# A change to a kernel

A Trainium2 kernel in raw Bass. Each change is traced through the code before it is run; then its result is given, and at the end why.

## The inputs

From the reference program:

~~~python
D_MODEL = 1024
BATCH = 1
SEQ = 512
DEPTH = 1
CHUNK = 64
N_MEM = 256
HEAD_DIM = 64
D_MIX = D_MODEL
FOX_HEADS = D_MIX // 2 // HEAD_DIM
CHK_HEADS = D_MIX // 2 // HEAD_DIM
D_FOX = FOX_HEADS * HEAD_DIM
D_CHK = CHK_HEADS * HEAD_DIM
LEFT_CHUNKS = 8
BAND = (LEFT_CHUNKS + 1) * CHUNK
MAX_REL = 128
N_REL = 2 * MAX_REL + 1
Q_BLOCK = 128
MEM_HEADS = 4
MEM_HEAD_DIM = D_MODEL // MEM_HEADS
D_FF = 4 * D_MODEL
EPS = 1e-6
D_IN = 3 * D_FOX + FOX_HEADS + 3 * D_CHK
D_MIX_2 = D_MODEL
ATT_HEADS = 8
ATT_KV_HEADS = 2
ATT_HEAD_DIM = 64
WINDOW = 128
ATT_BLOCK = 128
GLA_HEADS = 4
GLA_DK = 64
GLA_DV = 128
GLA_GATE_RANK = 16
GLA_TAU = 16.0
GLA_CHUNK = 64
PEER_HEADS = 8
PEER_QDIM = 256
N_KEYS = 128
N_EXPERTS = N_KEYS * N_KEYS
PEER_TOPK = 16
PEER_BLOCK = 128
NORM_EPS = 1e-6
ATT_Q_W = ATT_HEADS * ATT_HEAD_DIM
ATT_KV_W = ATT_KV_HEADS * ATT_HEAD_DIM
GLA_QK_W = GLA_HEADS * GLA_DK
GLA_V_W = GLA_HEADS * GLA_DV
IN_WIDTH = sum(IN_SIZES)
_drawn_inputs = setup_inputs
def setup_inputs(seed=0):
    out = dict(first_inputs(seed))
    for name, value in second_inputs(seed + 1).items():
        if name != "x":
            out[name + "_2"] = value
    return out
def setup_inputs(seed=0):
    import zlib
    import numpy as np
    out = dict(_drawn_inputs(seed))
    spreads = {}
    factors = {'b_ada_2': 6.126,
     'norm1_w_2': 8.0,
     'attn_sinks_2': 8.0,
     'gla_gate_bias_2': 8.0,
     'gla_norm_w_2': 8.0,
     'norm2_w_2': 8.0,
     'peer_wq_2': 7.655,
     'peer_subkeys_2': 7.643,
     'peer_u_2': 8.0,
     'peer_v_2': 7.606,
     'final_norm_w_2': 2.736}
    for name, (base, spread) in spreads.items():
        noise = np.random.default_rng([zlib.crc32(name.encode()), seed]).standard_normal(out[name].shape)
        drawn = base * np.exp(spread * noise) if base else spread * noise
        out[name] = __import__('jax').numpy.asarray(drawn.astype(out[name].dtype))
    for name, factor in factors.items():
        out[name] = (out[name] * factor).astype(out[name].dtype)
    return out
~~~

## The kernel

This version passes the check below. Parts that the changes do not touch are left out, as marked.

~~~python
import math
from contextlib import ExitStack
import numpy as np
import concourse.bass as bass
from concourse import mybir
F32 = mybir.dt.float32
F32R = mybir.dt.float32r
BF16 = mybir.dt.bfloat16
U32 = mybir.dt.uint32
ALU = mybir.AluOpType
ACT = mybir.ActivationFunctionType
AX = mybir.AxisListType
# ... lines 13 to 15 left out
D = 1024
KT = D // P
# ... lines 18 to 29 left out
MEM_HD = D // MEM_HEADS
FF_T = 4 * D // P // 2
# ... lines 32 to 39 left out
PEER_HEADS = 8
TOPK = 16
SLOTS = PEER_HEADS * TOPK
# ... lines 43 to 46 left out
RING = 8
TURNS = SLOTS // RING
LAG = 88
AHEAD = SLOTS - LAG
EARLY = 2 * RING
# ... lines 52 to 66 left out
def late(*event):
    return G_OUT2 + LATE.index(event)
# ... lines 69 to 85 left out
def build(nc, A, out):
    ctx = ExitStack()
    with ctx:
        def sb(name, shape, dt=F32):
            return ctx.enter_context(nc.sbuf_tensor(name, shape, dt))
        def sem(name):
            return ctx.enter_context(nc.semaphore(name))
        pair = [ctx.enter_context(nc.psum_tensor(f"bank{2 * i}_{2 * i + 1}", [P, 2 * COLS], F32)) for i in range(4)]
        bank = [pair[i // 2][:, i % 2 * COLS:(i % 2 + 1) * COLS] for i in range(8)]
        X = sb("x_res", [P, NB, D])
        XN = sb("x_norm", [P, NB, D])
# ... lines 97 to 102 left out
        GATE = sb("gate_rows", [P, 2, D])
        levelmask = sb("level_masks", [P, 8, P])
        FINROW = sb("final_gain_row", [P, D])
        WS, = below(("weights_split", [P, W_SLOTS, KT * COLS], F32R))
        W = sb("weights", [P, W_SLOTS, KT * COLS])
# ... lines 108 to 110 left out
        AREA = sb("area", [P, 16384])
        SCR = sb("scratch", [P, 4096])
        GROW = sb("gain_row", [P, D])
# ... lines 114 to 150 left out
        MX, memT = area(0, 2048, b=D), area(2048, 2048, b=MEM)
        mkT, mv, mqT = area(4096, 2048, b=MEM), area(6144, 2048, b=D), area(8192, 4096, b=TOK)
# ... lines 153 to 189 left out
            return bank[g % 2] if woven_proj(g) else bank[g % 4]
        def level_scores(n):
            return pair[n % 3].rearrange("p (i c) -> p i c", i=GLA_HEADS)[:, :, 0:P]
        def cross_scores(i):
            return level_scores((0, 1, 2, 0, 2, 1)[i])
        def value_bank(b):
            return bank[(6, 7, 4, 5)[b]]
        ada = SCR[:, 0:3072].rearrange("p (a b) -> p a b", b=D)
        crow = SCR[:, 3072:4096]
        diag = [GROW[:], SCR[:, 3072:4096]]
        def level_half(t, l, half):
            m = GLA_HALVES[l]
            return t.rearrange("p j (g r) -> p j g r", r=2 * m)[:, :, :, half * m:(half + 1) * m]
        def level_place(h):
            return 2 * (h % 2) + h // 2
        fade = [atto[:, 2 * i:2 * i + 2, :] for i in range(3)] + [XN[:, 2 * i:2 * i + 2, COLS:D] for i in range(2)]
        fade += [SCR[:, 1024 * i:1024 * (i + 1)].rearrange("p (j t) -> p j t", j=2) for i in range(3)] + [fade[2]]
        masked = SCR[:, 2048:4096].rearrange("p (a b) -> p a b", b=COLS)
        gq2 = HT[:, 0:4, :].rearrange("p (a j) t -> p a j t", a=2)
        gk2 = HT[:, 4:8, :].rearrange("p (a j) t -> p a j t", a=2)
        def scr(lo, n, dt=None, **dims):
            v = SCR[:, lo:lo + n]
            v = v.bitcast(dt) if dt else v
            return v.rearrange("p (a b) -> p a b", **dims) if dims else v
        topv, topi = scr(0, 256, b=TOPK), scr(256, 256, U32, b=TOPK)
        topf, bestv = scr(512, 64, b=TOPK), scr(576, 128, b=TOPK)
        bestp, bestf, eid = scr(704, 32, U32, b=TOPK), scr(736, 32, b=TOPK), scr(768, 32, b=TOPK)
        gates, expert = [scr(lo, 128, b=TOPK) for lo in (800, 1872)], scr(928, 256, U32, b=SLOTS)
        hid, wgt = scr(1184, 128), scr(1312, 128)
        gsum, ginv = scr(1448, 8), scr(1456, 8)
        iota = scr(1480, CAND)
        cand, candl, cande = (scr(1536 + 2 * CAND * i, 2 * CAND, b=CAND) for i in range(3))
        uring = [W[:, 2 * (k // 4), D * (k % 4):D * (k % 4 + 1)] for k in range(RING)]
        vring = [AREA[:, lo:lo + D] for lo in (1536, 2560, 4096, 5120, 6144, 7168, 8192, 9216)]
        onehot = [t[:, 0:TOPK * CAND].rearrange("p (k c) -> p k c", c=CAND)
                  for t in (levelmask[:].rearrange("p a b -> p (a b)"), SCR[:, 2048:3072])]
        token, acc = [pair[(2, 1, 0, 2)[b]] for b in range(NB)], [pair[(0, 2, 1, 0)[b]] for b in range(NB)]
        rowsum = SCR[:, 3072:4096]
        twin = [AREA[:, lo:lo + 2 * D] for lo in (10240, 12288, 14336)] + [W[:, 1, 0:2 * D]]
        twin += [W[:, i, lo:lo + 2 * D] for i in (0, 2) for lo in (0, 2 * D)]
        wdiag = GROW[:, 0:4 * P].rearrange("p (a b) -> p a b", b=P)
        early = [XN[:, 0, :], GROW[:], FINROW[:], rowsum]
        def up_slot(b, r):
            return early[r % RING] if b == 0 and r < EARLY and r % RING < 4 else uring[r % RING]
        rows_in_order = [(0, r) for r in range(AHEAD)]
        for r in range(0, LAG, 2):
            rows_in_order += [(0, AHEAD + r), (0, AHEAD + r + 1)]
            if r > 0:
                rows_in_order += [(1, r - 2), (1, r - 1)]
        rows_in_order += [(1, r) for r in range(LAG - 2, SLOTS)] + [(b, r) for b in (2, 3) for r in range(SLOTS)]
        place = {row: n for n, row in enumerate(rows_in_order)}
        assert len(place) == NB * SLOTS
        def dots(b, r):
            return SLOTS * (b - 1) + r + 1
        def landings(b, r):
            return 16 * ((SLOTS * max(b - 1, 0) + r) // RING + 1)
        x_landed = [sem(f"x_landed{b}") for b in range(NB)]
        consts_landed, c_landed, rows_landed = map(sem, ("consts_landed", "c_landed", "rows_landed"))
        row1_landed, row2_landed, row3_landed, mem_landed, mem_squared, sub_landed = map(sem, ("row1_landed", "row2_landed", "row3_landed", "mem_landed", "mem_squared", "sub_landed"))
        w_landed = [sem(f"w_landed{i}") for i in range(W_SLOTS)]
        ada_landed = [sem(f"ada_landed{i}") for i in range(3)]
        rel_landed = [sem(f"rel_landed{i}") for i in range(4)]
        u_landed, v_landed = ([sem(f"{t}_landed{i}") for i in range(RING)] for t in "uv")
        out_landed = sem("out_landed")
        w_used, ada_used, masks_ready, c_ready = map(sem, ("w_used", "ada_used", "masks_ready", "c_ready"))
        w_split_v, w_split, f_split, ident_ready, level_ready = map(sem, ("w_split_v", "w_split", "f_split", "ident_ready", "level_ready"))
        rstd_ready = sem("rstd_ready")
        scaled, squared, ff_added = map(sem, ("scaled", "squared", "ff_added"))
        ss_ready, xn_ready, tp_done, ht_ready = map(sem, ("ss_ready", "xn_ready", "tp_done", "ht_ready"))
        proj_done, proj_out = sem("proj_done"), sem("proj_out")
        post_ready, x_ready = sem("post_ready"), sem("x_ready")
        f_done, f_log = map(sem, ("f_done", "f_log"))
        diag_ready, gate_done, gate_ready = map(sem, ("diag_ready", "gate_done", "gate_ready"))
        head_ready, sc_done, mx_ready, p_ready = map(sem, ("head_ready", "sc_done", "mx_ready", "p_ready"))
        pt_done, pt_ready, pv_done, y_done = map(sem, ("pt_done", "pt_ready", "pv_done", "y_done"))
        z_done, z_log, decay_ready = map(sem, ("z_done", "z_log", "decay_ready"))
        fade_in, fade_out, gq_ready, gk_ready = map(sem, ("fade_in", "fade_out", "gq_ready", "gk_ready"))
        ga_done, ga_masked, ga_copied, ga_out = map(sem, ("ga_done", "ga_masked", "ga_copied", "ga_out"))
        go_done, go_sq, go_ss, go_rms, go_ready = map(sem, ("go_done", "go_sq", "go_ss", "go_rms", "go_ready"))
        gg_ready = sem("gg_ready")
# ... lines 270 to 276 stand in the diff
        hid_ready, hid_gelu, wgt_ready = map(sem, ("hid_ready", "hid_gelu", "wgt_ready"))
        wdiag_ready = sem("wdiag_ready")
        fin_x, fin_rms, fin_ready = map(sem, ("fin_x", "fin_rms", "fin_ready"))
        eps_ready = sem("eps_ready")
        act_step, dve_step, pool_step = sem("act_step"), sem("dve_step"), sem("pool_step")
        block = ctx.enter_context(nc.Block())
        def columns(name, first, step=1):
            src = A[name].rearrange("i p c -> p i c")
            return [src[:, first:first + step + 1:step, lo:lo + KT * HALF // 2] for lo in (0, KT * HALF // 2)]
        chunks = [A["w_in"][i] for i in range(4)] + columns("w_in", 4) + [A["w_in"][i] for i in range(6, 10)] + columns("w_in", 10)
        chunks += [A["w_mk"][0], A["w_mk"][1]] + columns("w_out", 0) + columns("w_out", 2) + [A["w_mk"][2], A["w_mk"][3]]
        chunks += [A["w_mv"][i] for i in range(4)] + [A["w_mq"][i] for i in range(4)] + columns("w_mo", 0) + columns("w_mo", 2)
        for r in range(2):
            chunks += [A["w_ff1"][8 * r + i] for i in range(8)]
            for n in range(2):
                chunks += columns("w_ff2", 8 * n + 2 * r, 4) + columns("w_ff2", 8 * n + 2 * r + 1, 4)
        chunks += columns("w_in_2", 6) + [A["w_in_2"][i] for i in (0, 1, 5, 2, 3, 4)] + columns("w_in_2", 8)
        chunks += [A["w_out_2"][i] for i in range(2)]
        assert len(chunks) == C_END
        splits = [c for c in range(C_OUT2) if c not in C_MK and not C_MV <= c < C_MQ]
        by_vector = [C_IN + i for i in (3, 5, 7, 9, 11)] + [C_MQ + 1, C_MQ + 3, C_MO + 3] + list(range(C_FF1 + 3, C_IN2))
        by_vector += [C_IN2 + i for i in (3, 4, 5, 8)]
        by_pool = [c for c in splits if c not in by_vector]
        def split_parts(c):
            s = c % W_SLOTS
            return W[:, s, 0:KT * HALF], WS[:, s, KT * HALF:2 * KT * HALF], WS[:, s, 0:KT * HALF]
        by_feature, by_token = [2, 2], [0, 4]
        ends = (by_feature * 2 + by_token) * 2 + by_feature + by_token * 2 + by_feature + [0, 2] * 2 + by_feature * 2
        ends += by_token * 2 + (by_feature * 4 + [0, 0, 0, 4] * 2) * 2 + by_token + by_feature + [1, 5] + by_feature + by_token
        assert len(ends) == C_OUT2 and sum(ends) == G_OUT2
        def used(c):
            if ends[c]:
                return proj_done, sum(ends[:c + 1])
            return w_used, ends[:c + 1].count(0)
        @block.sync
        def _(sp):
            for b in range(NB):
                sp.dma_start(X[:, b, :], A["x"][b]).then_inc(x_landed[b], 16)
            sp.dma_start(gcol[:], A["gain_cols"]).then_inc(consts_landed, 16)
            sp.dma_start(bfcol[:], A["b_fgt"]).then_inc(consts_landed, 16)
            sp.dma_start(wf, A["w_fgt"]).then_inc(consts_landed, 16)
            sp.dma_start(bada[:], A["b_ada"]).then_inc(consts_landed, 16)
            sp.dma_start(gbcol[:], A["gla_gate_bias"]).then_inc(consts_landed, 16)
            sp.dma_start(up[:], A["gla_gate_up"]).then_inc(consts_landed, 16)
            sp.dma_start(sinks[:], A["sinks"].partition_broadcast(P)).then_inc(consts_landed, 16)
            rows = 0
            for c in range(C_END):
                if c >= W_SLOTS:
                    sp.wait_ge(*used(c - W_SLOTS))
                shape = chunks[c].shape
                to = W[:, c % W_SLOTS, 0:math.prod(shape[1:])]
                if len(shape) == 3:
                    to = to.rearrange("p (i c) -> p i c", c=shape[-1])
                sp.dma_start(to, chunks[c]).then_inc(w_landed[c % W_SLOTS], 16)
                if c == C_FF1:
                    sp.dma_start(crow, A["c"].partition_broadcast(P)).then_inc(c_landed, 16)
                for r in range(rows, min(48, 2 * (c - C_FF1 - 2))):
                    if r >= 3:
                        sp.wait_ge(ada_used, r - 2)
                    sp.dma_start(ada[:, r % 3, :], A["w_ada"][r]).then_inc(ada_landed[r % 3], 16)
                    rows = r + 1
                if c == C_IN + 5:
                    sp.dma_start(GROW[:], A["gain_rows"][0].partition_broadcast(P)).then_inc(rows_landed, 16)
                    for i in range(4):
                        sp.dma_start(NWROW[:, i * P:(i + 1) * P], A["gla_norm"].partition_broadcast(P)).then_inc(rows_landed, 16)
                if c == C_OUT:
                    sp.wait_ge(sc_done, 2 * S_CHK)
                    sp.dma_start(MX, A["mem"]).then_inc(mem_landed, 16)
                if c in (C_OUT - 2, C_OUT):
                    for h in range(4) if c < C_OUT else range(4, HEADS):
# ... lines 347 to 350 left out
                        sp.dma_start(relb[:, h % 4, :], bass.AP(A["rel"].tensor, h * REL_W, [[1, P], [1, TOK]])).then_inc(rel_landed[h % 4], 16)
                if c == C_MO:
                    sp.wait_ge(x_ready, NB)
                    sp.dma_start(GROW[:], A["gain_rows"][1].partition_broadcast(P)).then_inc(row1_landed, 16)
                if c == C_FF1 + 8:
                    sp.wait_ge(x_ready, 2 * NB)
                    sp.dma_start(GROW[:], A["gain_rows"][2].partition_broadcast(P)).then_inc(row2_landed, 16)
            sp.wait_ge(proj_done, G_OUT2)
            sp.dma_start(subT, A["subkeys"]).then_inc(sub_landed, 16)
            sp.wait_ge(gq_ready, len(GLA_HALVES))
            sp.wait_ge(ga_done, NB * 8)
            sp.dma_start(wq[:, 0, :], A["w_pq"][0]).then_inc(wq_landed[0], 16)
            sp.wait_ge(go_done, NB)
            sp.wait_ge(go_ready, 2)
            sp.dma_start(wq[:, 1, :], A["w_pq"][1]).then_inc(wq_landed[1], 16)
            sp.wait_ge(go_ready, NB)
            for i in range(2, 4):
                sp.dma_start(wq[:, i, :], A["w_pq"][i]).then_inc(wq_landed[i], 16)
            sp.wait_ge(u_free[2], EARLY // RING)
            sp.dma_start(FINROW[:], A["gain_rows"][3].partition_broadcast(P)).then_inc(row3_landed, 16)
# ... lines 371 to 379 left out
        def _(pool):
# ... lines 381 to 423 left out
                g = levelmask[:, n + 1, :].rearrange("p (g r) -> p g r", r=2 * m)
                G = P // (2 * m)
                link(pool.affine_select(g, g, [[0, G], [1, 2 * m]], ALU.is_ge, 0.0, -m, 0))
                link(pool.affine_select(g, g, [[-2 * m, G], [0, 2 * m]], ALU.is_ge, 0.0, 0, 1))
                link(pool.affine_select(g, g, [[2 * m, G], [0, 2 * m]], ALU.is_ge, 0.0, m - 1, -1))
            pool.sem_inc(level_ready, 1)
            def keys(l):
                pool.wait_ge(fade_out, l + 1)
                if l >= 2:
                    pool.wait_ge(ga_done, NB * l)
                to, raw, fades = (level_half(t, l, 0) for t in (gk2[:, l % 2], gkT, fade[l]))
                if l < 2:
                    ins = pool.tensor_tensor(gk2[:, l], gkT, fade[l], ALU.mult)
                else:
                    ins = pool.tensor_tensor(to, raw, fades, ALU.mult)
                ins.then_inc(gk_ready, 1)
            for l in range(len(GLA_HALVES)):
                keys(l)
            pool.wait_ge(y_done, S_END)
            pool.wait_ge(go_ready, NB)
            pool.iota(iota, [[1, CAND]], 0, 0, allow_small_or_imprecise_dtypes=True).then_inc(claimed, 1)
            def up_row(r):
                k, turn = r % RING, r // RING
                if r % (SLOTS // QUARTERS) == 0:
                    pool.wait_ge(expert_ready, r // (SLOTS // QUARTERS) + 1)
                if r == 4:
                    pool.wait_ge(proj_done, late("out", NB - 1, 0) + 1)
                if r == EARLY:
                    pool.wait_ge(proj_done, late("out", NB - 1, 1) + 1)
                if turn > 0:
                    pool.wait_ge(u_free[k], turn)
                index = bass.IndirectOffsetOnAxis(ap=expert[:, 0, r:r + 1], axis=0)
                pool.indirect_dma_start(up_slot(0, r), None, A["peer_u"], index).then_inc(u_landed[k], 16)
            def down_row(r):
                k = r % RING
                if r in (0, 2, 6):
                    pool.wait_ge(proj_done, late("query", 1, (3, 7, 11)[(0, 2, 6).index(r)]) + 1)
                if r >= RING:
                    pool.wait_ge(row_summed, place[0, r - RING] + 1)
                index = bass.IndirectOffsetOnAxis(ap=expert[:, 0, r:r + 1], axis=0)
                pool.indirect_dma_start(vring[k], None, A["peer_v"], index).then_inc(v_landed[k], 16)
            def both_rows(b, r):
                k = r % RING
                if r % (SLOTS // QUARTERS) == 0:
                    pool.wait_ge(expert_ready, QUARTERS * b + r // (SLOTS // QUARTERS) + 1)
                if b == 1 and r == 0:
                    pool.wait_ge(proj_done, late("query", 1, 15) + 1)
                elif b == 1 and r == 3:
                    pool.wait_ge(sub_done, QUARTERS)
                elif b == 1 and 4 <= r < RING:
                    for i in range(2):
                        pool.wait_ge(u_free[2 * (r - 4) + i], TURNS)
                elif (b, r) >= (1, RING):
# ... lines 477 to 483 stand in the diff
                up_row(r)
            for r in range(LAG):
                down_row(AHEAD + r)
                both_rows(1, r)
            for r in range(LAG, SLOTS):
                both_rows(1, r)
            for b in (2, 3):
                for r in range(SLOTS):
                    both_rows(b, r)
        @block.scalar
        def _(act):
            steps = [0]
            def link(ins):
                steps[0] += 1
                ins.then_inc(act_step, 1)
                act.wait_ge(act_step, steps[0])
            def root(i, width):
                act.activation(ssq[:, i:i + 1], ssq[:, i:i + 1], ACT.Sqrt, scale=1.0 / width, bias=epsc[:]).then_inc(ss_ready, 1)
            def normed(n, b):
                i = STATS[n] + b
                act.wait_ge(rstd_ready, NB * NORMED.index(n) + b + 1 - 2 * (n > N_FF))
                act.activation(XN[:, b, :], X[:, b, :], ACT.Copy, scale=rstd[:, i:i + 1]).then_inc(xn_ready, 1)
            def squares(n, b):
                if n == N_MIX:
                    act.wait_ge(x_landed[b], 16)
                else:
                    done = {N_MEMPRE: 0, N_FF: 1, N_ATT2: 2, N_PEER: 3}[n]
                    act.wait_ge(x_ready, NB * done + b + 1)
                i = STATS[n] + b
                link(act.activation(XN[:, b, :], X[:, b, :], ACT.Square, accum_out=ssq[:, i:i + 1]))
                root(i, D)
            def transposed(n, scale, bias=None):
                for k in range(KT):
                    j = KT * n + k
                    act.wait_ge(tp_done, j + 1)
                    src, high = bank[4 + j % 4][:], HTH[:, k, :]
                    if bias is not None:
                        ins = act.activation(src, src, ACT.Identity, scale=scale[:, k:k + 1], bias=bias[:, k:k + 1])
                    elif scale is not None:
                        ins = act.activation(high, src, ACT.Copy, scale=scale[:, k:k + 1])
                    else:
                        ins = act.copy(high, src)
                    ins.then_inc(scaled, 1)
            def pair_scaled(p):
                for k in range(KT):
                    j = KT * (N_FF + p) + k
                    act.wait_ge(tp_done, j + 1)
                    act.activation(HTH[:, k, 2 * P * p:2 * P * (p + 1)], bank[4 + j % 4][:, 0:2 * P], ACT.Copy,
                                   scale=gcol[:, GC_FF, k:k + 1]).then_inc(scaled, 1)
            def turned(n, b, scale, bias):
                for i in range(2):
                    act.wait_ge(tp_done, KT * (n + 1) + 2 * b + i + 1)
# ... lines 536 to 543 left out
            def evac_post(s, first, following):
                for half in range(2):
                    for b in range(NB):
# ... lines 547 to 558 left out
                        if half == 1:
                            act.wait_ge(proj_out, g + 1)
                            link(act.activation(t, t, ACT.Identity, bias=psq[:, s, b, 0:1]))
                            act.activation(t, t, ACT.Sqrt, scale=1.0 / D, bias=epsc[:]).then_inc(post_ready, 1)
# ... lines 563 to 621 left out
            def chunk_projections(s):
# ... lines 623 to 633 left out
                if s in (S_CHK + 11, S_CHK + 12):
# ... lines 635 to 637 left out
                    act.activation(AREA[:, 2048 + D * b:2048 + D * (b + 1)], MX[:, b, :], ACT.Square,
                                   accum_out=ssq[:, i:i + 1]).then_inc(mem_squared, 1)
            def squares_y(b, half):
# ... lines 641 to 643 left out
                if half == 1:
                    link(ins)
                    root(i, D // 2)
            attention(S_FOX, S_MEM, chunk_projections)
            act.wait_ge(mem_squared, MB)
            for i in range(MB):
                root(STATS[N_MEM] + i, D)
            for i in range(NB):
                root(STATS[N_Y][0] + i, D // 2)
# ... lines 653 to 811 left out
            def weighted_diagonals(b, r):
                if r % (SLOTS // QUARTERS) == 0:
                    act.wait_ge(gates_ready, QUARTERS * b + r // (SLOTS // QUARTERS) + 1)
# ... lines 815 to 823 left out
            def sum_out(b):
                act.wait_ge(row_summed, place[b, SLOTS - 1] + 1)
# ... lines 826 to 829 left out
            def final_squares(b):
# ... lines 831 to 833 left out
                act.activation(ssq[:, i:i + 1], ssq[:, i:i + 1], ACT.Sqrt, scale=1.0 / D, bias=epsc[:]).then_inc(fin_rms, 1)
            def final_halves():
                b, i = NB - 1, 30 + NB - 1
                for half in range(2):
# ... lines 838 to 840 left out
                    if half == 0:
                        link(act.activation(ssq[:, i:i + 1], ssq[:, i:i + 1], ACT.Identity, scale=1.0 / D, bias=epsc[:]))
                act.activation(ssq[:, i:i + 1], ssq[:, i + 1:i + 2], ACT.Sqrt, scale=1.0 / D, bias=ssq[:, i:i + 1]).then_inc(fin_rms, 1)
# ... lines 844 to 862 left out
            evac(late("out", 1, 1), XN[:, 1, COLS:D])
            evac(late("out", 2, 1), XN[:, 2, COLS:D])
            squares(N_PEER, 1)
            evac(late("out", 3, 1), XN[:, 3, COLS:D])
# ... lines 867 to 877 left out
            for k in range(4):
                act.wait_ge(u_free[k], EARLY // RING)
# ... lines 880 to 922 left out
        def _(pe):
# ... lines 924 to 935 left out
            def arrived(c):
                if c in by_vector:
                    pe.wait_ge(w_split_v, by_vector.index(c) + 1)
                else:
                    pe.wait_ge(w_split, by_pool.index(c) + 1)
# ... lines 941 to 1239 left out
                ki, qi = crossing[i]
                l = 8 if i < 2 else 9
                pe.wait_ge(gq_ready, l)
                pe.wait_ge(gk_ready, l)
                if i < 3:
                    level_free(8 * NB - 3 + (i + 1) % 3)
                else:
                    pe.wait_ge(ga_out, NB + (1, 3, 2)[i - 3])
                for h in range(GLA_HEADS):
                    k, q = part(gk2[:, (l - 1) % 2], gq2[:, (l - 1) % 2], ki, qi, h)
                    ins = pe.matmul(cross_scores(i)[:, level_place(h), :], k, q, start=True, stop=True)
                ins.then_inc(ga_done, 1)
            def mixed_values(b):
                for h in range(GLA_HEADS):
                    for j in range(b + 1):
                        a = attd[:, b, :] if j == b else atto[:, crossing.index((j, b)), :]
                        at = level_place(h)
                        ins = pe.matmul(value_bank(b)[:, h * P:(h + 1) * P], a[:, at * P:(at + 1) * P],
                                        gv[:, j, h * GLA_DV:(h + 1) * GLA_DV], start=(j == 0), stop=(j == b))
                ins.then_inc(go_done, 1)
            pe.wait_ge(gate_ready, 4)
            pe.wait_ge(ga_masked, (MASKED_DVE - 1) * NB)
            pe.wait_ge(ga_copied, NB + 1)
            mixed_values(0)
            for i in range(4):
                cross(i)
            pe.wait_ge(ga_out, NB + 1)
            mixed_values(1)
            def key_scores(b, q):
                pe.wait_ge(sub_landed, 16)
                pe.wait_ge(proj_out, late("query", min(b, 1), 4 * q + 3) + 1)
                if QUARTERS * b + q >= 2:
                    pe.wait_ge(top_done, QUARTERS * b + q - 1)
                for s in range(4):
                    ins = pe.matmul(bank[6 + q % 2][:, s * P:(s + 1) * P], query_T(b, 4 * q + s), subT[:, 4 * q + s, :],
                                    start=True, stop=True)
                ins.then_inc(sub_done, 1)
            def token_rows(b):
                if b == 0:
                    pe.wait_ge(go_ready, NB)
                if b >= 2:
                    pe.wait_ge(acc_out, 2 * (b - 1))
                for k in range(KT):
                    ins = pe.transpose(token[b][:, k * P:(k + 1) * P], HT[:, k, b * P:(b + 1) * P], ident[:])
                ins.then_inc(token_ready, 1)
            def add_row(b, r):
                if b == 1 and r == 0:
                    pe.wait_ge(u_free[RING - 1], TURNS)
                if b > 1 and r == 0:
                    pe.wait_ge(dotted, dots(b - 1, SLOTS - 1))
                n = place[b, r]
                pe.wait_ge(wdiag_ready, n + 1)
                if b == 0:
# ... lines 1293 to 1299 stand in the diff
                    ins = pe.matmul(acc[b][:, cols], wdiag[:, n % 4, :], row[:, cols], start=(r == 0), stop=(r == SLOTS - 1))
                ins.then_inc(row_summed, 1)
            def ahead_of_row(b, r):
                if (b, r) == (0, 32):
                    token_rows(1)
                    key_scores(1, 2)
                if (b, r) == (0, 56):
                    key_scores(1, 3)
                if b > 1 and r == 4:
                    key_scores(b, 3)
                if 1 <= b < NB - 1:
                    if r in (48, 64):
                        key_scores(b + 1, (r - 48) // 16)
                    if r == 104:
                        token_rows(b + 1)
                    if r == 112:
                        key_scores(b + 1, 2)
            def group(kind, b, i):
                g = late(kind, b, i)
                if kind == "mixed":
                    pe.wait_ge(go_ready, b + 1)
                    ps = begin(g)
                    for j in range(4):
                        ins = pe.transpose(ps[:, j * P:(j + 1) * P], XN[:, b, (4 * i + j) * P:(4 * i + j + 1) * P], ident[:])
                    ins.then_inc(proj_done, 1)
                elif kind == "out":
                    pe.wait_ge(proj_out, late("mixed", b, 1) + 1)
                    plain_tok(C_OUT2 + i, HT, b, begin(g)[:]).then_inc(proj_done, 1)
                elif kind == "turn":
                    pe.wait_ge(xn_ready, BLOCKS[N_PEER] + b + 1)
                    ps = begin(g)
                    for j in range(4):
                        ins = pe.transpose(ps[:, j * P:(j + 1) * P], XN[:, b, (4 * i + j) * P:(4 * i + j + 1) * P], ident[:])
                    ins.then_inc(proj_done, 1)
                else:
                    pe.wait_ge(wq_landed[i // 4], 16)
                    pe.wait_ge(proj_out, late("turn", NB - 1 if b else 0, 1) + 1)
                    ps, tokens = begin(g), slice(P, TOK) if b else slice(0, P)
                    for k in range(KT):
                        at = k * COLS + (i % 4) * P
                        ins = pe.matmul(ps[:, 0:tokens.stop - tokens.start], wq[:, i // 4, at:at + P], HT[:, k, tokens],
                                        start=(k == 0), stop=(k == KT - 1))
                    ins.then_inc(proj_done, 1)
                    if b == 0 and i % 4 == 3:
                        key_scores(0, i // 4)
                    if b == 0 and i == 7:
                        token_rows(0)
            pe.wait_ge(ga_out, NB + 2)
            group("mixed", 0, 0)
            group("mixed", 0, 1)
            cross(4)
            pe.wait_ge(ga_out, NB + 4)
            group("out", 0, 0)
# ... lines 1353 to 1367 left out
        def _(dve):
# ... lines 1369 to 1389 left out
            def split_T(n, scale=None):
                for k in range(KT):
                    dve.wait_ge(scaled, KT * SCALED.index(n) + k + 1)
# ... lines 1393 to 1403 left out
            def split_pair(p):
                for k in range(KT):
                    j = KT * (N_FF + p) + k
                    dve.wait_ge(scaled, KT * (SCALED.index(N_FF) + p) + k + 1)
# ... lines 1408 to 1415 left out
            def split_turned(b):
                for i in range(2):
                    dve.wait_ge(scaled, KT * (SCALED.index(N_ATT2) + 1) + 2 * b + i + 1)
# ... lines 1419 to 1665 left out
                return ins
            def sums(dst, first, second):
                off = 0
                for a0, na, nb in CAND_PARTS:
                    for h in range(2) if na > 1 else (slice(0, 2),):
                        if na > 1:
                            shape = [P, na, nb]
                            to = dst[:, h, off:off + na * nb].rearrange("p (a b) -> p a b", b=nb)
                            ins = dve.tensor_tensor(to, first[:, h, a0:a0 + na, None].broadcast_to(shape),
                                                    second[:, h, None, 0:nb].broadcast_to(shape), ALU.add)
                        else:
                            ins = dve.tensor_tensor(dst[:, :, off:off + nb], second[:, :, 0:nb],
                                                    first[:, :, a0:a0 + 1].broadcast_to([P, 2, nb]), ALU.add)
                    off += na * nb
                return ins
            halves_v = topv.rearrange("p (h s) k -> p s h k", s=2)
            halves_i = topf.rearrange("p (h s) k -> p s h k", s=2)
            def pick(b, q, step):
                ls, hs = slice(4 * q, 4 * q + 4), slice(2 * q, 2 * q + 2)
                if step == 0:
                    dve.wait_ge(sub_done, QUARTERS * b + q + 1)
                    link(best_half(topv[:, ls, :], topi[:, ls, :], lambda i: bank[6 + q % 2][:, i * P:(i + 1) * P], left, 4))
                elif step == 1:
                    other_half(topv[:, ls, :], topi[:, ls, :], left, 4).then_inc(top_done, 1)
                    dve.wait_ge(top_done, QUARTERS * b + q + 1)
                elif step == 2:
                    sums(cand, halves_v[:, 0, hs], halves_v[:, 1, hs])
                    link(dve.tensor_copy(topf, topi[:, ls, :]))
                    link(dve.tensor_scalar(halves_i[:, 0], halves_i[:, 0], float(N_KEYS), None, ALU.mult))
                    link(sums(cande, halves_i[:, 0], halves_i[:, 1]))
                    link(best_half(bestv[:, hs, :], bestp, lambda i: cand[:, i, :], candl, 2))
                    link(other_half(bestv[:, hs, :], bestp, candl, 2))
                    link(dve.tensor_copy(bestf, bestp))
                else:
                    if b == 2:
                        dve.wait_ge(row_summed, place[0, (SLOTS // QUARTERS) * (q + 1) - 1] + 1)
                    shape = [P, TOPK, CAND]
                    for i in range(2):
                        ins = dve.tensor_tensor(onehot[i], iota[:, None, :].broadcast_to(shape),
                                                bestf[:, i, :, None].broadcast_to(shape), ALU.is_equal)
                    link(ins)
                    for i in range(2):
                        ins = dve.tensor_tensor(onehot[i], onehot[i], cande[:, i, None, :].broadcast_to(shape), ALU.mult)
                    link(ins)
                    for i in range(2):
                        ins = dve.tensor_reduce(eid[:, i, :], onehot[i], AX.X, ALU.add)
                    link(ins)
                    dve.tensor_copy(expert[:, b % 2, 2 * TOPK * q:2 * TOPK * (q + 1)].rearrange("p (h k) -> p h k", k=TOPK),
                                    eid).then_inc(expert_ready, 1)
                    dve.tensor_tensor(gates[b % 2][:, hs], bestv[:, hs], bestv[:, hs, 0:1].broadcast_to([P, 2, TOPK]), ALU.subtract).then_inc(gate_in, 1)
            def hidden(b, r):
                k = r % RING
                if b == 0:
# ... lines 1719 to 1725 stand in the diff
            def head_done(h):
                dve.wait_ge(u_free[RING - 1], 2 * h + 2)
                dve.sem_inc(hid_ready, 1)
            def normalise(b, q):
                dve.wait_ge(gate_exp, QUARTERS * b + q + 1)
                g = gates[b % 2][:, 2 * q:2 * q + 2, :]
                link(dve.tensor_reduce(gsum[:, 0:2], g, AX.X, ALU.add))
                link(dve.reciprocal(ginv[:, 0:2], gsum[:, 0:2]))
                dve.tensor_tensor(g, g, ginv[:, 0:2, None].broadcast_to([P, 2, TOPK]), ALU.mult).then_inc(gates_ready, 1)
            def weights(h):
                dve.wait_ge(hid_gelu, h + 1)
                cols = slice(TOPK * h, TOPK * (h + 1))
                dve.tensor_tensor(wgt[:, cols], hid[:, cols], gates[0][:, h, :], ALU.mult).then_inc(wgt_ready, 1)
            def add_experts(b):
                dve.wait_ge(acc_out, 2 * b + 2)
                link(dve.tensor_tensor(rowsum, rowsum, GATE[:, 1, :], ALU.mult))
                dve.tensor_tensor(X[:, b, :], X[:, b, :], rowsum, ALU.add).then_inc(fin_x, 1)
            def final_norm(b):
                dve.wait_ge(row3_landed, 16)
                dve.wait_ge(fin_rms, b + 1)
                link(dve.reciprocal(rstd[:, 30 + b:31 + b], ssq[:, 30 + b:31 + b]))
                dve.scalar_tensor_tensor(out=X[:, b, :], in0=X[:, b, :], scalar=rstd[:, 30 + b:31 + b], in1=FINROW[:],
                                         op0=ALU.mult, op1=ALU.mult).then_inc(fin_ready, 1)
            dve.wait_ge(claimed, 1)
            def between(b, r):
                if b == 0:
                    if r == 0:
                        for step in range(4):
                            pick(0, 1, step)
                    if r in (8, 12, 14):
                        add_mixed((8, 12, 14).index(r) + 1)
                    if r in (13, 16, 20):
                        reciprocal_root(N_PEER, (13, 16, 20).index(r) + 1)
                    if r in (24, 30, 36, 42):
                        pick(0, 2, (24, 30, 36, 42).index(r))
                    if r in (56, 64, 68, 74):
                        pick(0, 3, (56, 64, 68, 74).index(r))
                    if r in (60, 66, 84, 92):
                        normalise(0, (60, 66, 84, 92).index(r))
                    if r in (80, 82, 92, 94):
                        weights((80, 82, 92, 94).index(r))
                else:
                    if r in (4, 10, 15, 20):
                        pick(b, 2, (4, 10, 15, 20).index(r))
                    if r in (26, 32, 37, 42):
                        pick(b, 3, (26, 32, 37, 42).index(r))
                    if r in (22, 46, 70):
                        normalise(b, (22, 46, 70).index(r) + 1)
                    if b == 1 and r in (2, 18):
                        weights(r // 16 + 6)
                    if b == 1 and r == 1:
                        head_done(PEER_HEADS - 1)
                    if r == (104 if b == 1 else 52):
# ... lines 1779 to 1786 left out
                if b + 1 < NB:
                    if r in (88, 94, 99, 104):
                        pick(b + 1, 0, (88, 94, 99, 104).index(r))
                    if r in (110, 116, 120, 125):
                        pick(b + 1, 1, (110, 116, 120, 125).index(r))
# ... lines 1792 to 1796 left out
            for b in range(NB):
                dve.wait_ge(token_ready, b + 1)
                for r in range(SLOTS):
                    between(b, r)
                    hidden(b, r)
            dve.wait_ge(row_summed, NB * SLOTS)
            for half in range(2):
                cols = slice(half * COLS, (half + 1) * COLS)
                link(dve.tensor_tensor(rowsum[:, cols], acc[NB - 1][:, cols], GATE[:, 1, cols], ALU.mult))
                dve.tensor_tensor(X[:, NB - 1, cols], X[:, NB - 1, cols], rowsum[:, cols], ALU.add).then_inc(fin_x, 1)
            i = 30 + NB - 1
            dve.wait_ge(row3_landed, 16)
            dve.wait_ge(fin_rms, NB)
            link(dve.reciprocal(rstd[:, i:i + 1], ssq[:, i:i + 1]))
            for half in range(2):
                cols = slice(half * COLS, (half + 1) * COLS)
                dve.scalar_tensor_tensor(out=X[:, NB - 1, cols], in0=X[:, NB - 1, cols], scalar=rstd[:, i:i + 1], in1=FINROW[:, cols],
                                         op0=ALU.mult, op1=ALU.mult).then_inc(fin_ready, 1)
def pack(w, cols=HALF):
    k, n = w.shape
    return w.reshape(k // D, KT, P, n // cols, cols).transpose(3, 0, 2, 1, 4).reshape(-1, P, KT * cols)
def column(v, width=P):
    return v.reshape(-1, width).T
def layouts(i):
    w_in, w_in_2 = i["w_in"][0], i["w_in_2"][0]
    nf = HEADS * HD
    a = {}
    a["x"] = i["x"][0].reshape(NB, P, D)
    a["mem"] = i["mem"][0].reshape(MB, P, D).transpose(1, 0, 2)
    a["c"] = i["c_2"]
    main = np.concatenate([w_in[:, :3 * nf], w_in[:, 3 * nf + HEADS:]], axis=1)
    a["w_in"] = pack(main)
    f = np.zeros((D, 72), np.float32)
    bf = np.zeros((P, 1), np.float32)
    for part in range(3):
        f[:, 32 * part:32 * part + HEADS] = w_in[:, 3 * nf:3 * nf + HEADS]
        bf[32 * part:32 * part + HEADS, 0] = i["b_fgt"][0]
    a["w_fgt"] = f.reshape(KT, P, 72).transpose(1, 0, 2).reshape(P, -1)
    a["b_fgt"] = bf
    for n in ("w_out", "w_mk", "w_mv", "w_mq", "w_mo", "w_ff1", "w_ff2"):
        a[n] = pack(i[n][0])
    a["w_out_2"] = pack(i["w_out_2"][0], COLS)
    a["w_pq"] = pack(i["peer_wq_2"][0], COLS)
    aq = w_in_2[:, :512].reshape(D, 2, 4, HD).transpose(0, 2, 1, 3).reshape(D, 512)
    ak, av, gq, gk, gv, gg, glr = np.split(w_in_2[:, 512:], np.cumsum([128, 128, 256, 256, 512, 512]), axis=1)
    third = np.concatenate([gk, glr, np.zeros((D, 512 - 256 - GLA_RANK), np.float32)], axis=1)
    a["w_in_2"] = pack(np.concatenate([aq, ak, av, gq, third, gv, gg], axis=1))
    rel = np.clip(np.arange(REL_W) - (P - 1), -MAX_REL, MAX_REL) + MAX_REL
    a["rel"] = i["rel_bias"][0][:, rel]
    a["gain_cols"] = np.stack([column(v) for v in (
        i["g_mix_pre"][0], np.concatenate([i["g_fox_out"][0], i["g_chk_out"][0]]), i["g_mem_kv"][0],
        i["g_mem_pre"][0], i["g_ff_pre"][0], i["norm1_w_2"][0], i["norm2_w_2"][0])], axis=1)
    a["gain_rows"] = np.stack([i["g_mix_post"][0], i["g_mem_post"][0], i["g_ff_post"][0], i["final_norm_w_2"]])[:, None, :]
    a["gla_norm"] = i["gla_norm_w_2"]
    a["gla_gate_up"] = i["gla_gate_up_2"][0]
    a["gla_gate_bias"] = column(i["gla_gate_bias_2"][0])
    a["sinks"] = i["attn_sinks_2"]
    a["w_ada"] = i["w_ada_2"][0].T.reshape(48, P, D)
    a["b_ada"] = column(i["b_ada_2"][0])
# ... lines 1856 to 1862 stand in the diff
    from concourse.bass_utils import run_bass_kernel_spmd
    nc = bacc.Bacc("TRN2", target_bir_lowering=False, num_devices=1)
    arrays, args = {}, {}
    for name, a in layouts({k: np.asarray(v) for k, v in inputs.items()}).items():
        a = np.ascontiguousarray(a)
        arrays[f"in_{name}"] = a
        args[name] = nc.dram_tensor(f"in_{name}", a.shape, mybir.dt.from_np(a.dtype), kind="ExternalInput").ap()
    out = nc.dram_tensor("out", (NB, P, D), F32, kind="ExternalOutput").ap()
    build(nc, args, out)
    r = run_bass_kernel_spmd(nc, [arrays], core_ids=[0])
    return r.results[0]["out"].reshape(1, TOK, D)
~~~

## The check

Each version is built for the chip and then run in the instruction-level simulator with its race detector on. The run must end, and the outputs must be finite and agree with the reference within bounds. A version can fail by a data race, a semaphore race, a deadlock, NaN or inf, wrong values, a read of memory that it has not written, or a refusal by the build. The simulator fills memory that was never written with NaN and refuses most reads of bytes that still belong to an earlier tile. The race detector takes semaphore waits and drains, with what follows from them, as order. Queue order serves between TensorE's matmuls and transposes, except in the row-tile case below; on another engine it does not order a compute instruction's write after an earlier compute instruction's read, whatever the distance. It also counts as data races, when nothing orders them, two engines on one PSUM bank and 32-partition quadrant, reads included; two matmuls from different row tiles of one tiling mode into one bank and quadrant; and two Pool instructions in which different Q7 cores both read or both write the same 16 partitions, the cores being counted from each operand's start partition. A wait on an engine's compute instruction covers its earlier compute instructions. Most reads of SBUF or PSUM bytes last written under another tensor's name are refused, padding included.

## Change 1, to the kernel above

~~~diff
--- before.py
+++ after.py
@@ -270,7 +270,7 @@
         wq_landed = [sem(f"wq_landed{i}") for i in range(4)]
         sub_done, top_done, token_ready = map(sem, ("sub_done", "top_done", "token_ready"))
         gate_in, gate_exp, expert_ready, claimed = map(sem, ("gate_in", "gate_exp", "expert_ready", "claimed"))
-        both_landed = [sem(f"both_landed{i}") for i in range(RING)]
+        ahead_landed, behind_landed = ([sem(f"{t}_half_landed{i}") for i in range(RING)] for t in "uv")
         u_free = [sem(f"u_free{i}") for i in range(RING)]
         dotted, row_summed, gates_ready = map(sem, ("dotted", "row_summed", "gates_ready"))
         acc_out = sem("acc_out")
@@ -477,7 +477,8 @@
                     before = (b, r - RING) if r >= RING else (b - 1, SLOTS + r - RING)
                     pool.wait_ge(row_summed, place[before] + 1)
                 index = bass.IndirectOffsetOnAxis(ap=expert[:, b % 2, r:r + 1], axis=0)
-                pool.indirect_dma_start(twin[k], None, A["peer_uv"], index).then_inc(both_landed[k], 16)
+                pool.indirect_dma_start(twin[k][:, 0:D], None, A["peer_u"], index).then_inc(ahead_landed[k], 16)
+                pool.indirect_dma_start(twin[k][:, D:2 * D], None, A["peer_v"], index).then_inc(behind_landed[k], 16)
             for r in range(SLOTS):
                 if r >= LAG:
                     down_row(r - LAG)
@@ -1293,7 +1294,7 @@
                     pe.wait_ge(v_landed[r % RING], landings(0, r))
                     row = vring[r % RING]
                 else:
-                    pe.wait_ge(both_landed[r % RING], landings(b, r))
+                    pe.wait_ge(behind_landed[r % RING], landings(b, r))
                     row = twin[r % RING][:, D:2 * D]
                 for half in range(2):
                     cols = slice(half * COLS, (half + 1) * COLS)
@@ -1719,7 +1720,7 @@
                     dve.wait_ge(u_landed[k], landings(0, r))
                     row = up_slot(0, r)
                 else:
-                    dve.wait_ge(both_landed[k], landings(b, r))
+                    dve.wait_ge(ahead_landed[k], landings(b, r))
                     row = twin[k][:, 0:D]
                 dve.tensor_tensor_reduce(out=row, in0=row, in1=token[b][:], scale=1.0, scalar=0.0,
                                          op0=ALU.mult, op1=ALU.add, accum_out=hid[:, r:r + 1]).then_inc(u_free[k] if b == 0 else dotted, 1)
@@ -1856,7 +1857,6 @@
     a["subkeys"] = i["peer_subkeys_2"][0].reshape(16, N_KEYS, P).transpose(2, 0, 1)
     a["peer_u"] = i["peer_u_2"][0]
     a["peer_v"] = i["peer_v_2"][0]
-    a["peer_uv"] = np.concatenate([i["peer_u_2"][0], i["peer_v_2"][0]], axis=1)
     return a
 def kernel(**inputs):
     import concourse.bacc as bacc
~~~

### Trace

1. Hunks in order.
   - Semaphores: `both_landed` (8) becomes `ahead_landed` and `behind_landed` (8 each).
   - Pool, `both_rows`: one gather from `peer_uv` into `twin[k]` becomes two, `peer_u` into `[:, 0:D]` and `peer_v` into `[:, D:2 * D]`, same index column.
   - PE, `add_row`: waits `behind_landed`, reads the second half.
   - DVE, `hidden`: waits `ahead_landed`, reads and rewrites the first half.
   - `layouts`: `peer_uv` goes.

2. Do the semaphores fit? The printed lists come to about 133 before and 141 after, taking `W_SLOTS` as 3 from the slot numbers used. The Trainium skill's architecture overview gives 256 per core. The names `u_half_landed0` and `v_half_landed0` differ from `u_landed0` and `v_landed0`. No printed line still names `both_landed` or `peer_uv`.

3. Are the gathers legal and the same data? `peer_u` and `peer_v` are already gathered by `up_row` and `down_row` into [128, 1024] slots with the same kind of offset. The old row was `concatenate([u, v], axis=1)`, so columns 0:1024 held u and 1024:2048 held v. Each half still receives the same 4096 bytes per partition, and the names W and AREA are unchanged. Both come from Pool, the engine for indirect DMA.

4. Wait values. `landings(b, r)` is `16 * ((128*(b-1) + r)//8 + 1)`. Row (1,0) waits 16, (1,8) 32, (2,0) 272, (3,127) 16*48 = 768. Each slot gets 128*3/8 = 48 gathers per semaphore, at 16 each: 768. Each semaphore has one DMA per turn, so one gather's part-counts cannot stand in for the other's.

5. Can the next turn's increment arrive while a wait is open? For (1,8) Pool does `pool.wait_ge(row_summed, place[before] + 1)` with before = (1,0). PE increments `row_summed` after its `behind_landed[0]` wait, which orders that semaphore. For `ahead_landed[0]`, DVE's wait precedes the dot that raises `dotted`; the diagonal for that row needs the dot, and PE waits `wdiag_ready, n + 1`. The ACT lines in `weighted_diagonals` joining `dotted` to the diagonal are left out. The same chain was already needed to keep the old gather off DVE's `out=row` write, and the change leaves it alone.

6. First-turn overwrites, rows (1,0) to (1,7). Both gathers stand after the same branch of Pool waits. At r = 4, `twin[4]` is `W[:, 0, 0:2D]`, which is `uring[0]` and `uring[1]`; Pool waits `u_free[0]` and `u_free[1]` at `TURNS` first. The V half covers `uring[1]`, released by the second of those. For r = 0 the wait is `late("query", 1, 15) + 1`, and for r = 3 `sub_done`; neither moved past either gather.

7. Does PE or DVE lose an order by watching one half only? DVE touches columns 0:D alone and waits the gather that fills them. PE reads D:2D alone and waits `behind_landed`. The Trainium skill's DMA page says DMAs on one engine are not ordered; neither consumer relies on one half's arrival for the other.

8. The less visible reader is the index tile. The V gather reads `expert[:, b % 2, r]`, and DVE no longer waits for that gather. `pick(3, 0, 3)` rewrites `expert[:, 1, 0:32]` at `between(2, 104)`, with the explicit `row_summed` wait only for b == 2. By then DVE has done `hidden(2, 103)`, whose u gather was issued after Pool saw `row_summed` at place[2,95] + 1. PE reached that only after waiting `behind_landed` for every row of b = 1, so all its V gathers had finished. Quarter 1 at r = 125, and quarters 2 and 3 at b = 3, r = 20 and 42, come later still. For b = 2 over b = 0 the wait `place[0, 32*(q+1)-1]` stands and concerns `down_row`, unchanged.

9. Can DVE now run too far ahead and overwrite `hid`? `hidden(2, 0)` needs a u gather issued after `row_summed` for (1,120); that is the same gate the joint gather had. The gather's issue point, not the V arrival, supplied that order. `token` and `acc` banks keep their waits.

10. Deadlock: Pool adds no wait, only a second issue, and each new semaphore has its producer before its consumer, in row order. At the end `row_summed` at `NB * SLOTS` covers every V gather, and the dots cover every u gather.

11. Weighing. No fault is found. The riskiest new access is the V gather's read of `expert` against `pick(3, 0, 3)`, closed by Pool's `row_summed, place[before] + 1` wait through the later u gather that DVE waits on. The remaining doubt is the left-out ACT code. The version is expected to pass.

Verdict before the run: it passes the check (chance of passing: 91 in 100).

### Result

The version passed the check. It also gave the right result on a Trainium2 chip.

## Why change 1 passed

A near version failed with a semaphore race:

~~~text
SemaphoreRace: DVE (I-18459) waits for semaphore $123 u_landed0 >= 256, which can be met by Pool (I-1183) (incremented it to 256) and also by Pool (I-1248) (incremented it to 272): on hardware the wait may pass after either.
~~~

From that version to this one:

~~~diff
--- before.py
+++ after.py
@@ -243,5 +243,5 @@
             return SLOTS * (b - 1) + r + 1
         def landings(b, r):
-            return 16 * ((SLOTS * b + r) // RING + 1)
+            return 16 * ((SLOTS * max(b - 1, 0) + r) // RING + 1)
         x_landed = [sem(f"x_landed{b}") for b in range(NB)]
         consts_landed, c_landed, rows_landed = map(sem, ("consts_landed", "c_landed", "rows_landed"))
@@ -271,4 +271,5 @@
         sub_done, top_done, token_ready = map(sem, ("sub_done", "top_done", "token_ready"))
         gate_in, gate_exp, expert_ready, claimed = map(sem, ("gate_in", "gate_exp", "expert_ready", "claimed"))
+        ahead_landed, behind_landed = ([sem(f"{t}_half_landed{i}") for i in range(RING)] for t in "uv")
         u_free = [sem(f"u_free{i}") for i in range(RING)]
         dotted, row_summed, gates_ready = map(sem, ("dotted", "row_summed", "gates_ready"))
@@ -477,6 +478,6 @@
                     pool.wait_ge(row_summed, place[before] + 1)
                 index = bass.IndirectOffsetOnAxis(ap=expert[:, b % 2, r:r + 1], axis=0)
-                pool.indirect_dma_start(twin[k][:, 0:D], None, A["peer_u"], index).then_inc(u_landed[k], 16)
-                pool.indirect_dma_start(twin[k][:, D:2 * D], None, A["peer_v"], index).then_inc(v_landed[k], 16)
+                pool.indirect_dma_start(twin[k][:, 0:D], None, A["peer_u"], index).then_inc(ahead_landed[k], 16)
+                pool.indirect_dma_start(twin[k][:, D:2 * D], None, A["peer_v"], index).then_inc(behind_landed[k], 16)
             for r in range(SLOTS):
                 if r >= LAG:
@@ -1294,5 +1295,5 @@
                     row = vring[r % RING]
                 else:
-                    pe.wait_ge(v_landed[r % RING], landings(b, r))
+                    pe.wait_ge(behind_landed[r % RING], landings(b, r))
                     row = twin[r % RING][:, D:2 * D]
                 for half in range(2):
@@ -1720,5 +1721,5 @@
                     row = up_slot(0, r)
                 else:
-                    dve.wait_ge(u_landed[k], landings(b, r))
+                    dve.wait_ge(ahead_landed[k], landings(b, r))
                     row = twin[k][:, 0:D]
                 dve.tensor_tensor_reduce(out=row, in0=row, in1=token[b][:], scale=1.0, scalar=0.0,
~~~

The place most easily broken is the handover from block 0 to block 1. Pool issues `both_rows(1, 0)` after all of block 0's up rows without waiting for DVE to consume the last turn of them. `twin[0]` lies in `AREA`, not in `uring`, so for (1,0) the printed waits are on `expert_ready`, which DVE raises before its row (0,104), and on `proj_done`, not on `u_free[0]`.

The near version raised `u_landed[k]` from both streams. DVE's wait for 256 is `landings(0, 120)`; the increment to 272 is likely the u gather of (1,0), since the old formula gives `landings(1, 0)` = 272. Nothing orders that gather's increment after DVE's wait or after the increments that the wait counts, so either increment can meet it, as the message says.

V was worse by the code (not run): after `down_row(40)`, `v_landed[0]` stands at 96, and the gather of (1,0) would bring it to 112, the value PE awaits for row (0,48).

`ahead_landed` and `behind_landed` give the twin ring its own counts, and `max(b - 1, 0)` starts them at 16. On each, the next turn follows `pool.wait_ge(row_summed, place[before] + 1)`. The deciding rule, from the message: no second increment may meet a wait unless ordered after it or after the increments that it counted. The DMA page agrees: one semaphore per in-flight slot.

The trace in hindsight. The forecast was right. Steps 4 and 5 decided it: one gather per turn on each new semaphore, values 16, 32, 272 and 768, and the next turn held by `row_summed`. Step 2's 133 and 141 recount correctly, as do step 8's rows (2,103) and (2,95). The trace never asked what sharing `u_landed` with block 0 would do, so it missed why separate semaphores matter. Step 5's `ahead_landed` order rests on the left-out `weighted_diagonals` lines, as stated; the pass settles that doubt for the race detector. The chip's right result is separate evidence.

To carry over. When a gather is split or moved to another ring, check each landing semaphore for a second stream that can raise it before the first stream's last wait without being ordered after the increments that this wait counts, especially where the new ring's slots do not wait for the old ring's release.
